# A change to a kernel

A Trainium2 kernel in Tile. Each change is traced through the code before it is run; then its result is given, and at the end why.

## The inputs

From the reference program:

~~~python
D_MODEL = 1024
BATCH = 1
SEQ = 1024
DEPTH = 1
D_FF = 2816
HEAD_DIM = 64
NSA_HEADS = 8
NSA_KV_GROUPS = 2
NSA_HPG = NSA_HEADS // NSA_KV_GROUPS
CMP_BLOCK = 32
CMP_STRIDE = 16
CMP_HIDDEN = 256
SEL_BLOCK = 64
SEL_TOP_N = 16
SEL_Q_BLOCK = 64
WINDOW = 512
WIN_Q_BLOCK = 128
FOX_HEADS = 8
FOX_Q_BLOCK = 128
MEM_LEN = 256
MEM_HEADS = 4
MEM_HEAD_DIM = D_MODEL // MEM_HEADS
NUM_BUCKETS = 32
MAX_DISTANCE = 128
RMS_EPS = 1e-6
NEG_INF = -1e30
FORCE_BONUS = 1e4
NSA_Q = NSA_HEADS * HEAD_DIM
NSA_KV = NSA_KV_GROUPS * HEAD_DIM
FOX_W = FOX_HEADS * HEAD_DIM
IN_SPLITS = (NSA_Q, NSA_KV, NSA_KV, NSA_KV, NSA_KV, NSA_KV, NSA_KV, 3 * NSA_HEADS,
             FOX_W, FOX_W, FOX_W, FOX_HEADS, D_MODEL, D_MODEL)
IN_WIDTH = NSA_Q + 6 * NSA_KV + 3 * NSA_HEADS + 3 * FOX_W + FOX_HEADS + 2 * D_MODEL
kernel_name = 'hybrid_nsa_fox_macaron'
~~~

The reference program's inputs, by name, type and shape:

~~~text
x: float32 [1, 1024, 1024]
mem: float32 [1, 256, 1024]
rel_bias_table: float32 [32, 8]
ffn1_norm: float32 [1, 1024]
ffn1_w_gate: float32 [1, 1024, 2816]
ffn1_w_up: float32 [1, 1024, 2816]
ffn1_w_down: float32 [1, 2816, 1024]
mix_norm: float32 [1, 1024]
mix_w_in: float32 [1, 1024, 4896]
mix_b_forget: float32 [1, 8]
cmp_pos_k: float32 [1, 32, 64]
cmp_pos_v: float32 [1, 32, 64]
cmp_k_w1: float32 [1, 2048, 256]
cmp_k_w2: float32 [1, 256, 64]
cmp_v_w1: float32 [1, 2048, 256]
cmp_v_w2: float32 [1, 256, 64]
w_up_nsa: float32 [1, 512, 1024]
w_up_fox: float32 [1, 512, 1024]
mix_w_out: float32 [1, 1024, 1024]
mem_q_norm: float32 [1, 1024]
mem_kv_norm: float32 [1, 1024]
mem_w_q: float32 [1, 1024, 1024]
mem_w_kv: float32 [1, 1024, 2048]
mem_w_o: float32 [1, 1024, 1024]
ffn2_norm: float32 [1, 1024]
ffn2_w_gate: float32 [1, 1024, 2816]
ffn2_w_up: float32 [1, 1024, 2816]
ffn2_w_down: float32 [1, 2816, 1024]
final_norm: float32 [1024]
~~~

## The kernel

This version passes the check below. Parts that the changes do not touch are left out, as marked.

~~~python
import math
from contextlib import ExitStack
import numpy as np
import concourse.bass as bass
import concourse.tile as tile
from concourse import mybir
from concourse.masks import make_identity
F32 = mybir.dt.float32
F32R = mybir.dt.float32r
BF16 = mybir.dt.bfloat16
AF = mybir.ActivationFunctionType
ALU = mybir.AluOpType
# ... lines 13 to 15 left out
P = 128
S = 1024
D = 1024
NT = S // P
KC = D // P
# ... lines 21 to 25 left out
_OFF = dict(qn=0, kc=512, vc=640, ks=768, vs=896, kw=1024, vw=1152, g=1280, qf=1304, kf=1816,
            vf=2328, f=2840, ga=2848, gb=3872)
VW = 288
RVL = 384
def _pack(a):
    units, index = [], {}
    def add(key, u):
        u = u.reshape(P, -1)
        if u.shape[1] < 1024:
            u = np.concatenate([u, np.zeros((P, 1024 - u.shape[1]), np.float32)], 1)
        index[key] = len(units)
        units.append(u)
    def col(key, w, c0, n=P):
        add(key, w[:, c0:c0 + n].reshape(-1, P, n).transpose(1, 0, 2))
    def ffn(n):
        for c in range(NFF):
            col(("g" + n, c), a[f"ffn{n}_w_gate"][0], c * P)
            col(("u" + n, c), a[f"ffn{n}_w_up"][0], c * P)
            add(("d" + n, c), a[f"ffn{n}_w_down"][0][c * P:(c + 1) * P])
    kv = a["mem_w_kv"][0]
    for c in range(8):
        col(("mk", c), kv, c * P)
    for ch in range(2):
        for j in range(4):
            add(("mv", ch, j), kv[j * 256:(j + 1) * 256, D + ch * 512:D + ch * 512 + 512]
                .reshape(2, P, 512).transpose(1, 0, 2))
    ffn("1")
    w = a["mix_w_in"][0]
    for n in ("kc", "vc", "ks", "kw"):
        col((n, 0), w, _OFF[n])
# ... lines 56 to 64 stand in the diff
    for n in ("k", "v"):
        for j in range(4):
            add(("c" + n, j), a[f"cmp_{n}_w1"][0][j * 512:(j + 1) * 512].reshape(4, P, 256).transpose(1, 0, 2))
    for n, k in (("ua", "w_up_nsa"), ("ub", "w_up_fox")):
        for c in range(4):
            add((n, c), a[k][0][:, c * 256:(c + 1) * 256].reshape(4, P, 2, P).transpose(1, 2, 0, 3))
    for n, k in (("wo", "mix_w_out"), ("mo", "mem_w_o")):
        for b in range(2):
            for ch in range(2):
                for j in range(2):
                    add((n, b, ch, j), a[k][0].reshape(2, 2, 2, P, D)[j, :, b, :, ch * 512:ch * 512 + 512].transpose(1, 0, 2))
    for c in range(8):
        col(("mq", c), a["mem_w_q"][0], c * P)
    ffn("2")
    return units, index
# ... lines 80 to 94 left out
def _arrays(inputs):
# ... lines 96 to 98 left out
    arrays = {
        "x": a["x"][0].reshape(NT, P, D),
        "mem": a["mem"][0].reshape(2, P, D),
        "w": np.stack(units),
        "gains": np.stack([a[n].reshape(D) for n in _NORMS]),
        "gmem": a["mem_kv_norm"].reshape(KC, P).T,
        "tbl": a["rel_bias_table"],
        "bf": a["mix_b_forget"].reshape(1, 8),
        "pos": np.stack([a["cmp_pos_" + n][0].reshape(16, P).T for n in "kv"]),
        "w2": np.stack([a[f"cmp_{n}_w2"][0].reshape(2, P, 64).transpose(1, 0, 2) for n in "kv"]),
# ... lines 109 to 121 left out
class Op:
    def __init__(self, on, run, after, uses, rank, delay, table):
        self.on, self.run, self.after, self.uses = on, run, after, uses
# ... lines 125 to 127 left out
        for a in after:
            a.heirs.append(self)
        for u in uses:
            u.users += 1
class Plan:
# ... lines 133 to 139 left out
    def op(self, on, run, reads=(), writes=(), rank=0.0, delay=0.0, table=None, hold=()):
        after, uses = {}, {}
        acc = [(x, False) for x in reads] + [(x, True) for x in writes]
        acc = [(x if isinstance(x, tuple) else (x, None), w) for x, w in acc]
        for (b, key), w in acc:
# ... lines 145 to 152 left out
        o = Op(on, run, list(after.values()), list(uses.values()), rank, delay, table)
        for (b, key), w in acc:
            if w:
                b.log = [e for e in b.log if key is not None and e[0] != key]
            b.log.append((key, o, w))
        self.ops.append(o)
# ... lines 159 to 178 left out
    def order(self, eps=60.0):
# ... lines 180 to 183 left out
        while len(done) < len(self.ops):
# ... lines 185 to 188 left out
            for o in ready:
# ... lines 190 to 192 left out
                for e in o.on:
# ... lines 194 to 196 left out
                    starts.append((t, o.rank, e, o))
# ... lines 198 to 206 left out
            for u in o.uses:
                pool, cap = self.caps[u.tag]
                if not u.open:
                    u.open, u.since = True, t
                    u.slot = self.pools[pool].pop(0)[1]
                    cap.pop(0)
                u.users -= 1
                u.until = max(u.until, o.end + 200.0)
                if not u.users:
                    for f in (self.pools[pool], cap):
                        f.append((u.until, u.slot))
# ... lines 218 to 225 left out
        return sorted(done, key=lambda o: o.start)
# ... lines 227 to 241 left out
class Halves:
# ... lines 243 to 248 left out
    def bufs(self, hf, k):
        return [self.t[hf][s][k // 2] for s in range(2)]
    def at(self, hf, k, a=0, b=512):
        return [self.t[hf][s][k // 2]()[:, (k % 2) * 512 + a:(k % 2) * 512 + b] for s in range(2)]
class Forms:
# ... lines 254 to 260 left out
    def bufs(self, i, k):
        return [self.t[i][s][k // 2] for s in range(2)]
    def at(self, i, k):
        return [self.t[i][s][k // 2]()[:, (k % 2) * 512:(k % 2) * 512 + 512] for s in range(2)]
class Block:
# ... lines 266 to 284 left out
    def buf(self, tag, dtype=F32):
        pool = TAGS[tag][0]
        n = {"u": 1024, "h": 512, "ps": 512, "sm": 8}[pool]
        return Buf(tag, lambda slot: self.pools[pool].tile([P, n], dtype, name=tag, tag=f"{pool}{slot}", bufs=1))
    def dram(self, shape, name):
        t = self.dr.tile(shape, F32, name=name)
        return Buf(None, lambda _: t)
# ... lines 292 to 298 left out
    def pe(self, ns, run, reads, writes):
        self.plan.op({"PE": ns}, lambda _: run(), reads, writes, self.r)
        self.r += ns * self.rate / 1000
    def act(self, n, run, reads, writes, count=1, sbuf=False, acc=False, table=None, rank=None, hold=()):
        ns = 0.833 * n + 53 * count + sbuf * 40 + 93 * acc
        self.plan.op({"ACT": ns}, lambda _: run(), reads, writes, self.r if rank is None else rank, table=table,
                     hold=hold)
    def dve(self, ns, run, reads, writes, rank=None, delay=0.0):
        self.plan.op({"DVE": ns}, lambda _: run(), reads, writes, self.r if rank is None else rank, delay)
    def pool(self, ns, run, reads, writes, rank=None):
        self.plan.op({"POOL": ns}, lambda _: run(), reads, writes, self.r if rank is None else rank)
    def dma(self, nbytes, run, reads, writes, rank=None):
        self.plan.op({"SP": max(60.0, nbytes / 350.0)}, lambda _: run(), reads, writes,
                     self.r if rank is None else rank, 2000.0)
    def mm3(self, out, a, b, first, last, more=False):
        mm = self.nc.tensor.matmul
        mm(out, a[0], b[0], start=first, stop=False, skip_group_check=more)
        mm(out, a[0], b[1], start=False, stop=False, skip_group_check=more)
        mm(out, a[1], b[0], start=False, stop=last, skip_group_check=more)
    def tr(self, out, src):
        k = src.shape[0]
        self.nc.tensor.transpose(out, src, self.ident[0:k, 0:k])
    def split(self, n, src, hi, lo, reads, wh, wl, scale=None, count=1, rank=None, sbuf=False):
        nc = self.nc
        sc = scale if callable(scale) else lambda: scale
        def f():
            for s, h in zip(src(), hi()):
                if scale is None:
                    nc.scalar.copy(h, s)
                else:
                    nc.scalar.activation(h, s, AF.Copy, scale=sc())
        def g():
            for s, h, l in zip(src(), hi(), lo()):
                if scale is None:
                    nc.vector.tensor_sub(l, s, h.bitcast(F32))
                else:
                    nc.vector.scalar_tensor_tensor(l, s, sc(), h.bitcast(F32), op0=ALU.mult, op1=ALU.subtract)
        self.act(n, f, reads, wh, count=count, rank=rank, sbuf=sbuf, hold=[b[0] if isinstance(b, tuple) else b for b in wl])
        self.dve(1.04 * n + 70 * count, g, list(reads) + list(wh), wl, rank=rank)
    def weight(self, key, lead=14.0, parts=1):
        nc = self.nc
        r = self.r - lead
        if key in self.kept:
            parts = [self.buf("w", F32R) for _ in range(2)]
            for b, d in zip(parts, self.kept[key]):
                self.dma(524288, lambda b=b, d=d: nc.sync.dma_start(b().bitcast(F32), d()), [d], [b], r)
            return parts
        raw, hi, lo = self.buf("wr"), self.buf("w", F32R), self.buf("w", F32R)
        if parts > 1:
            n = 1024 // parts
            for j in range(parts):
                cut = lambda b, j=j: [b()[:, j * n:j * n + n]]
                self.dma(4 * P * n, lambda c=cut, j=j: nc.sync.dma_start(c(raw)[0], self.io["w"][self.index[key]][:, j * n:j * n + n]),
                         [], [(raw, j)], r + 2 * j)
                self.split(n, lambda c=cut: c(raw), lambda c=cut: c(hi), lambda c=cut: c(lo), [(raw, j)], [(hi, j)], [(lo, j)],
                           rank=r + 4, sbuf=True)
            return hi, lo
        self.dma(524288, lambda: nc.sync.dma_start(raw(), self.io["w"][self.index[key]]), [], [raw], r)
        self.act(1024, lambda: nc.scalar.copy(hi(), raw()), [raw], [hi], sbuf=True, rank=r + 4, hold=[lo])
        self.dve(1135, lambda: nc.vector.tensor_sub(lo(), raw(), hi().bitcast(F32)), [raw, hi], [lo], rank=r + 4)
        return hi, lo
    def ahead_of(self, keys, r0, r1):
        r = self.r
        for n, key in enumerate(keys):
# ... lines 363 to 367 left out
    def gain(self, name, lead=20.0):
# ... lines 369 to 373 left out
    def wake(self, n):
        ps = self.buf("T4")
        def run():
            for _ in range(n):
                self.tr(ps()[:, 0:P], self.ident)
# ... lines 379 to 383 left out
        key = lambda j: j if parts > 1 else None
# ... lines 385 to 398 left out
    def norm_T(self, x, g, put, writes, key):
        xn = self.buf("xn")
        self.rms(x, g, xn, slack=1000.0)
        for j in range(2):
            ps = self.buf("T")
            def tr(ps=ps, j=j):
                for q in range(4):
                    self.tr(ps()[:, q * P:(q + 1) * P], xn()[:, (4 * j + q) * P:(4 * j + q + 1) * P])
# ... lines 407 to 411 left out
    def norm_into(self, x, g, H, t):
        hf, off = t // 4, (t % 4) * P
        put = lambda s, k: H.t[hf][s][k // 2]().rearrange("p (k t) -> p k t", k=2)[:, :, off:off + P]
        self.norm_T(x, g, put, lambda s, j: H.t[hf][s][2 * j:2 * j + 2], t % 4)
    def proj(self, key, hT, evac, lead=14.0):
        w = self.weight(key, lead)
        for hf in range(2):
            ps = self.buf("mm")
            for k in range(KC):
                def run(hf=hf, k=k, ps=ps):
                    self.mm3(ps(), [z()[:, k * P:(k + 1) * P] for z in w], hT.at(hf, k), k == 0, k == KC - 1)
                self.pe(681, run, list(w) + hT.bufs(hf, k), [ps])
            evac(hf, ps)
# ... lines 425 to 429 left out
    def left_sums(self, key0, key1, lead=12.0):
        nc = self.nc
        raw = [self.buf("wa") for _ in range(2)]
        for b, key in zip(raw, (key0, key1)):
# ... lines 434 to 451 left out
    def seven(self, key0, key1, F, use, apart=False):
# ... lines 453 to 455 left out
        vt = self.buf("vt")
        v, d = lambda: vt()[:, 0:512], lambda: vt()[:, 512:1024]
        def product(i, bank, first):
            w = make(i)
            for k in range(4):
                def run(k=k):
                    self.mm3(bank(), [w()[:, s * 512 + k * P:s * 512 + (k + 1) * P] for s in range(2)], F.at(i, k),
                             first and k == 0, k == 3, not first)
# ... lines 464 to 486 left out
    def norm_forms(self, x, g, F, t):
        nc, off, half = self.nc, (t % 4) * P, t // 4
# ... lines 489 to 491 left out
        for j in range(2):
            ps = self.buf("T4")
            def tr(ps=ps, j=j):
                for q in range(4):
                    self.tr(ps()[:, q * P:(q + 1) * P], xn()[:, (4 * j + q) * P:(4 * j + q + 1) * P])
# ... lines 497 to 504 left out
        part = lambda ij: F.raw[4 * ij[1] + t % 4]()[:, ij[0] * 512:ij[0] * 512 + 512]
# ... lines 506 to 522 left out
    def mix_pairs(self, F, pairs, ahead, between=lambda n: None):
        nc = self.nc
        def maker(keys):
# ... lines 526 to 532 left out
            def use(i, j, view, reads):
                d, gate = dst[i], keys[i][0] in ("ga", "gb")
# ... lines 535 to 552 left out
    def plain(self, F):
        hT = Halves(self, "h", F)
# ... lines 555 to 562 left out
    def load_rows(self, name, e, lead=8.0, rank=None):
# ... lines 564 to 574 left out
    def load_q(self, name, Q, hi_at, lead=14.0):
# ... lines 576 to 584 left out
    def ffn_up(self, n, F, between={}):
        nc, H = self.nc, NFF // 2
        gd = {i: self.dram([H, P, 512], f"gd{n}_{i}") for i in self.LEFT}
        def parts(c):
            sg = [self.buf("sg") for _ in range(2)]
            at = lambda i, j, sg=sg: sg[i]()[:, j * 512:j * 512 + 512]
            def gate(i, j, view, reads, sg=sg, at=at):
                self.act(512, lambda: nc.scalar.activation(at(i, j), view(), AF.Silu), reads, [(sg[i], j)], table="silu")
# ... lines 593 to 601 left out
            for i, parts in self.LEFT.items():
                src = [(sg[ji[1]], ji[0]) for ji in parts[:2]]
                part = lambda ji, at=at: at(ji[1], ji[0])
# ... lines 605 to 641 left out
        def load(i, k, m, lead=10.0):
# ... lines 643 to 669 left out
    def out_ahead(self, name, forms, r0, r1):
        r = self.r
        work = [(i, k) for i in forms for k in (0, 2)]
# ... lines 673 to 680 left out
        def load(i, k, m, lead=10.0):
# ... lines 682 to 689 left out
    def blocks_out(self, H, load, x, done, scale):
# ... lines 691 to 696 left out
        def stage(i, bank, first, evac):
            def one(k, q, t, g, w):
                def run():
                    self.mm3(bank[t](), [b()[:, q * 512 + t * P:q * 512 + (t + 1) * P] for b in g],
                             [b()[:, q * 512:q * 512 + 512] for b in w], first and k == 0, k == H - 1, not first)
# ... lines 702 to 740 left out
    def memory_kv(self, lead):
# ... lines 742 to 751 left out
        for j in range(4):
            ps = self.buf("T4")
            for q in range(2):
                k = 2 * j + q
                def tr(k=k, q=q, ps=ps):
                    for t, m in enumerate(ms):
                        self.tr(ps()[:, q * 256 + t * P:q * 256 + t * P + P], m()[:, k * P:k * P + P])
# ... lines 759 to 778 left out
        ps = self.buf("T")
        self.plan.op({"PE": 450}, lambda _, ps=ps: nc.tensor.matmul(ps()[:, 0:256], one()[:, 0:P], dg()[:, 0:256], start=True, stop=True),
                     [dg, one], [ps], late)
        self.act(256, lambda ps=ps: nc.scalar.copy(rb()[:, 0:256], ps()[:, 0:256]), [ps], [rb], rank=late)
# ... lines 783 to 786 left out
        at = lambda k, a, b: [mT[s][k // 4]()[:, (k % 4) * 256 + a:(k % 4) * 256 + b] for s in range(2)]
        def keys(c):
            w, ps, kt = self.weight(("mk", c), MK[c], 1 if c else 2), self.buf("mm"), self.buf("cc", F32R)
            for k in range(KC):
                def run(k=k):
                    self.mm3(ps()[:, 0:256], [z()[:, k * P:(k + 1) * P] for z in w], at(k, 0, 256), k == 0, k == KC - 1)
# ... lines 793 to 798 left out
        def values(ch):
# ... lines 800 to 805 left out
            for j in range(4):
                w = self.weight(("mv", ch, j))
                for t in range(2):
                    def run(j=j, t=t, w=w):
                        for q in range(2):
                            k = 2 * j + q
                            self.mm3(pv[t](), at(k, t * P, t * P + P), [z()[:, q * 512:q * 512 + 512] for z in w],
                                     k == 0, k == KC - 1)
                    self.pe(1362, run, list(w) + [mT[s][j // 2] for s in range(2)], [pv[t]])
            for t in range(2):
                vt = [self.buf("cc", F32R) for _ in range(2)]
# ... lines 817 to 822 left out
    def compress(self):
# ... lines 824 to 843 left out
        def chain(wi, which):
# ... lines 845 to 853 left out
            for half in range(2):
                flat = self.buf("flat")
                view = lambda flat=flat: flat().rearrange("p (a g n) -> p a g n", g=2, n=64)
                for g in range(2):
                    def add(g=g, half=half, v=view, kc=kc, pos=pos):
                        src = kc[g]().rearrange("p (n a two) -> p a two n", a=8, two=2)
                        nc.vector.tensor_tensor(v()[:, :, g, 0:63], src[:, :, 0, half:half + 63],
                                                pos()[:, 8 * half:8 * half + 8].unsqueeze(2).to_broadcast([P, 8, 63]), op=ALU.add)
# ... lines 862 to 867 left out
            for j in range(4):
                w1 = self.weight(("c" + which, j))
                def run(j=j, w1=w1, fl=fl, ph=ph):
                    for q in range(4):
                        a = 4 * j + q
                        self.mm3(ph()[:, 0:256], [z()[:, (a % 8) * P:(a % 8 + 1) * P] for z in fl[a // 8]],
                                 [z()[:, q * 256:(q + 1) * 256] for z in w1], a == 0, a == 15)
# ... lines 875 to 885 left out
            self.dve(340, lambda u=u, v=v: nc.vector.scalar_tensor_tensor(u(), u(), 1.0, v(), op0=ALU.add, op1=ALU.mult),
                     [(vu, 0)], [(vu, 1)], delay=1400.0)
            pt = self.buf("T")
            def tr(u=u, pt=pt):
                for q in range(2):
                    self.tr(pt()[:, q * P:(q + 1) * P], u()[:, q * P:(q + 1) * P])
            self.pe(218, tr, [(vu, 1)], [pt])
            ht = self.buf("cs", F32R)
            self.split(256, lambda pt=pt: [pt()[:, 0:256]], lambda ht=ht: [ht()[:, 0:256]], lambda ht=ht: [ht()[:, 256:512]],
                       [pt], [(ht, 0)], [(ht, 1)], scale=0.5)
            wv = lambda q, w2=w2: [w2()[:, s * P + q * 64:s * P + q * 64 + 64] for s in range(2)]
            hv = lambda q, a, b, ht=ht: [ht()[:, s * 256 + q * P + a:s * 256 + q * P + b] for s in range(2)]
            if which == "k":
                po = self.buf("mm")
                def run(po=po, wv=wv, hv=hv):
                    for q in range(2):
                        self.mm3(po()[0:64, 0:P], wv(q), hv(q, 0, P), q == 0, q == 1)
                self.pe(650, run, [w2, ht], [po])
                at = [(g, slice(64 * e, 64 * e + 64)) for g in range(2) for e in range(2)]
                def out(po=po, at=at):
                    for g, e in at:
                        nc.scalar.copy(kcc[g]()[e, 0:64], po()[0:64, 64 * g:64 * g + 64])
# ... lines 908 to 912 left out
            else:
                for g in range(2):
                    po = self.buf("mm")
                    def run(g=g, po=po, wv=wv, hv=hv):
                        for q in range(2):
                            self.mm3(po()[0:64, 0:64], hv(q, 64 * g, 64 * g + 64), wv(q), q == 0, q == 1)
                    self.pe(650, run, [w2, ht], [po])
                    for a in range(2):
                        v, yes = vcs[a][g], slice(64 * a, 64 * a + 64)
                        self.split(64, lambda po=po: [po()[0:64, 0:64]], lambda v=v, yes=yes: [v()[yes, 0:64]],
                                   lambda v=v, yes=yes: [v()[yes, 64:P]], [po], [(v, 0)], [(v, 1)])
        return [lambda: chain(0, "k"), lambda: chain(1, "v")]
    def bias_rows(self):
# ... lines 926 to 932 left out
        ps = self.buf("mm")
# ... lines 934 to 936 left out
        row = self.dram([1, 8 * RVL], "rvrow")
        self.rv = self.dram([P, 8 * RVL], "rv")
        self.dma(12288, lambda: nc.sync.dma_start(row().rearrange("o (h u) -> (o h) u", u=RVL), neg()[0:8, 0:RVL]), [neg], [row])
        self.dma(1572864, lambda: nc.sync.dma_start(self.rv(), row().to_broadcast([P, 8 * RVL])), [row], [self.rv])
    def small_columns(self, hT, V):
        nc = self.nc
        self.gate = self.keep([P, NT, 24], "gate")
        area = self.buf("area")
        gf = lambda: area()[:, 0:NT * 32].rearrange("p (t n) -> p t n", n=32)
        ws = [self.weight(("sv", j)) for j in range(3)]
        for t in range(NT):
            ps = self.buf("mm")
            off = (t % 4) * P
            for j, (k0, k1) in enumerate(((0, 3), (3, 6), (6, 8))):
                def run(t=t, k0=k0, k1=k1, off=off, ps=ps):
                    for k in range(k0, k1):
                        w = [z()[:, (k - k0) * VW:(k - k0 + 1) * VW] for z in ws[k0 // 3]]
                        self.mm3(ps()[:, 0:VW], hT.at(t // 4, k, off, off + P), w, k == 0, k == KC - 1)
                self.pe(400 * (k1 - k0), run, list(ws[j]) + sum([hT.bufs(t // 4, k) for k in range(k0, k1)], []), [ps])
            v4 = lambda s, t=t: [V[j // 2][j % 2]()[:, t * P + 64 * s:t * P + 64 * s + 64] for j in range(4)]
            vb = [(V[j // 2][j % 2], t // 4) for j in range(4)]
            self.split(256, lambda ps=ps: [ps()[:, 64 * j:64 * j + 64] for j in range(4)], lambda v=v4: v(0), lambda v=v4: v(1),
                       [ps], vb, vb, count=4)
            self.act(32, lambda t=t, ps=ps: nc.scalar.copy(gf()[:, t, :], ps()[:, 2 * P:VW]), [ps], [(area, t)])
        gate = self.gate
        self.act(192, lambda: nc.scalar.activation(gate(), gf()[:, :, 0:24], AF.Tanh, scale=0.5), [area], [gate], table="exp")
        def fin():
            nc.vector.tensor_scalar(gate(), gate(), 0.5, 0.5, op0=ALU.mult, op1=ALU.add)
            nc.vector.tensor_scalar_mul(gate()[:, 0, 0:8], gate()[:, 0, 0:8], self.rowmask)
        self.dve(400, fin, [], [gate])
        self.forget(area, gf)
    def forget(self, area, gf):
# ... lines 969 to 978 left out
        def one():
            nc.vector.tensor_tensor(z(), gf()[:, :, 24:32], bf().unsqueeze(1).to_broadcast([P, NT, 8]), op=ALU.add)
# ... lines 981 to 998 left out
        ps, pt, one = self.buf("mm"), self.buf("mm"), self.ones(self.r)
# ... lines 1000 to 1005 left out
        self.pe(110, lambda: self.tr(pt()[0:64, 0:P], cs()[:, 0:64]), [cs], [pt])
        self.dve(210, lambda: nc.vector.tensor_copy(ct()[0:64, 0:P], pt()[0:64, 0:P]), [pt], [ct])
        self.cd = self.dram([8, S], "cd")
        self.dma(32768, lambda: nc.sync.dma_start(self.cd().rearrange("h (b p) -> (h b) p", p=P), ct()[0:64, 0:P]), [ct], [self.cd])
    def proj_q(self, key, hT, Q, hi_at, **k):
        def evac(hf, ps):
            sl = slice(hf * 512, hf * 512 + 512)
            for e in range(2):
                h0 = hi_at[e]
                self.split(512, lambda e=e: [ps()[64 * e:64 * e + 64, :]], lambda e=e, h0=h0: [Q[e]()[h0:h0 + 64, sl]],
                           lambda e=e, h0=h0: [Q[e]()[64 - h0:128 - h0, sl]], [ps], [(Q[e], hf)], [(Q[e], hf)], scale=-0.125)
        self.proj(key, hT, evac, **k)
    def proj_k(self, key, hT, K1, K2, **k):
        nc = self.nc
        def evac(hf, ps):
            sl = slice(hf * 512, hf * 512 + 512)
            for e in range(2):
                src = lambda e=e: ps()[64 * e:64 * e + 64, :]
                def copies(e=e, src=src):
                    for a in (0, 64):
                        nc.scalar.copy(K1[e]()[a:a + 64, sl], src())
                self.act(1024, copies, [ps], [(K1[e], hf)], count=2)
                def rest(e=e, src=src):
                    nc.vector.tensor_sub(K2[e]()[0:64, sl], src(), K1[e]()[0:64, sl].bitcast(F32))
                def again(en, e=e, src=src):
                    if en == "DVE":
                        nc.vector.tensor_sub(K2[e]()[64:P, sl], src(), K1[e]()[64:P, sl].bitcast(F32))
                    else:
                        nc.scalar.copy(K2[e]()[64:P, sl], K2[e]()[0:64, sl].bitcast(F32))
# ... lines 1035 to 1054 stand in the diff
        def evac(hf, ps):
            t = self.buf("t")
            self.act(512, lambda: nc.scalar.activation(t(), ps(), AF.Tanh, scale=0.5), [ps], [t], table="exp")
            self.dma(262144, lambda: nc.sync.dma_start(self.gd[name][c]()[:, hf * 512:hf * 512 + 512], t()),
                     [t], [(self.gd[name][c], hf)])
        self.proj(key, hT, evac, **k)
    def group(self, kind, i, nb, r, Q, K1, K2, V, bias, out, unit, last=True, k0=0, tri=False, edge=False, extra=None, gate=None):
        nc = self.nc
        mm = nc.tensor.matmul
        rank = self.r
        pe = lambda ns, run, reads, writes: self.plan.op({"PE": ns}, lambda _: run(), reads, writes, rank)
        keys = lambda bs, b: [(x, h) for x in bs for h in range((b + 3) // 4)]
        p, m, l = [self.buf("p") for _ in range(2)], [self.buf("sm") for _ in range(2)], self.buf("sm")
        total = 0.0
        row = [nb[e] * P for e in range(2)]
        for e in range(2):
# ... lines 1071 to 1073 left out
            for j, (b, w) in enumerate(pieces):
                end = j == len(pieces) - 1
                st = self.buf("s")
                def scores(e=e, b=b, w=w, st=st):
                    q = Q[e]()[:, i[e] * P:(i[e] + 1) * P]
                    c = w * P
                    ks = slice((k0 + b) * P, (k0 + b) * P + c)
                    mm(st()[:, 0:c], q, K1()[:, ks], start=True, stop=False)
                    mm(st()[:, 0:c], q, K2()[:, ks], start=False, stop=True)
# ... lines 1083 to 1090 left out
                def biased(e=e, b=b, w=w, j=j, st=st):
                    at = b * P if kind == "fox" else S - row[e] + b * P
                    add = self.edge[:, 0:w * P] if edge and not j else bias[e]()[:, at:at + w * P]
                    self.ttr_min(p[e]()[:, b * P:(b + w) * P], st()[:, 0:w * P], add,
# ... lines 1095 to 1100 left out
        def over():
            nc.vector.reciprocal(l()[:, 0:2], l()[:, 0:2])
            if gate is not None:
                nc.vector.tensor_mul(l()[:, 0:2], l()[:, 0:2], gate())
        self.dve(100 if gate is None else 240, over, [self.gate] if gate else [], [l], rank)
# ... lines 1106 to 1118 left out
        def put(v, y, stop=False, to=slice(0, 256)):
            mm(pv()[:, to], v, y, start=unit["fresh"], stop=stop)
            unit["fresh"] = False
        for j, (b0, n) in enumerate(banks):
            pt, hi, lo = self.buf("T"), self.buf("pt", F32R), self.buf("pt", F32R)
            cols = [(b, e) for b in range(n) for e in range(2) if b0 + b < nb[e]]
            size = len(cols) * P
            def tr(b0=b0, cols=cols, pt=pt):
                for k, (b, e) in enumerate(cols):
                    self.tr(pt()[:, k * P:(k + 1) * P], p[e]()[:, (b0 + b) * P:(b0 + b + 1) * P])
            pe(109 * len(cols), tr, p, [pt, self.turn])
            cut = lambda x, w=size: [x()[:, 0:w]]
            self.split(size, lambda x=pt, c=cut: c(x), lambda x=hi, c=cut: c(x), lambda x=lo, c=cut: c(x),
                       [pt], [hi], [lo], rank=rank)
            if extra and j == len(banks) - 1:
                pe(240, lambda: [put(extra[1](), y()) for y in extra[2]], extra[0], [pv])
            def prod(b0=b0, n=n, j=j, hi=hi, lo=lo, size=size):
                for b in range(n):
                    v, w = V()[:, (k0 + b0 + b) * P:(k0 + b0 + b + 1) * P], min(256, size - b * 256)
                    stop = last and j == len(banks) - 1 and b == n - 1
                    for y in (hi, lo):
                        put(v, y()[:, b * 256:b * 256 + w], stop and y is lo, slice(256 - w, 256))
            pe(120 * len(cols), prod, [hi, lo] + keys([V], k0 + b0 + n), [pv])
            total += 229 * len(cols)
        if last:
            t, (oc, key) = self.buf("t"), out
            def halves():
                for j in range(2):
                    nc.scalar.copy(t()[0:64, j * 256:j * 256 + 256], pv()[64 * j:64 * j + 64, 0:256])
            def add():
                if kind == "fox":
                    nc.gpsimd.tensor_add(oc()[r:r + 64, i[0] * P:i[0] * P + 256], t()[0:64, 0:256], t()[0:64, 256:512])
                else:
                    for e in range(2):
                        nc.gpsimd.tensor_add(oc()[64 * e:64 * e + 64, i[0] * P:i[0] * P + P],
                                             t()[0:64, e * P:e * P + P], t()[0:64, 256 + e * P:256 + e * P + P])
            self.act(512, halves, [pv], [t], count=2, rank=rank)
            self.pool(740 if kind == "fox" else 980, add, [t], [(oc, key)], rank)
        self.r += total * self.rate / 1000
    def blocks_rows(self, c, Q, kcc, be):
        nc, out, zs = self.nc, [self.buf("zt", F32R) for _ in range(2)], []
        z = self.buf("zz")
        for e in range(2):
            ps, m, l = self.buf("mm"), self.buf("sm"), self.buf("sm")
# ... lines 1163 to 1170 left out
            def biased(e=e, ps=ps, rows=rows):
                w = be()[:, e * P + 56:e * P + 120]
                w = bass.AP(tensor=w.tensor, offset=w.offset, ap=[w.ap[0], [-8, 8], [1, 64]])
                nc.vector.tensor_tensor(rows(), ps().rearrange("p (i c) -> p i c", c=64), w, op=ALU.add)
# ... lines 1175 to 1179 left out
            self.dve(602, lambda l=l, rows=rows: nc.vector.tensor_reduce(l()[:, 0:8], rows(), axis=AX, op=ALU.add), [(z, e)], [l])
            def over(l=l, h=2 * c + e):
                nc.vector.reciprocal(l()[:, 0:8], l()[:, 0:8])
                nc.vector.tensor_mul(l()[:, 0:8], l()[:, 0:8], self.gate()[:, :, h])
            self.dve(300, over, [self.gate], [l])
            self.dve(602, lambda l=l, rows=rows, wide=wide: nc.vector.tensor_tensor(rows(), rows(), wide(l), op=ALU.mult), [l], [(z, e)])
        for j in range(2):
            ps = self.buf("T")
            def tr(j=j, ps=ps):
                for k in range(2):
                    for e in range(2):
                        at = e * 512 + (2 * j + k) * P
                        self.tr(ps()[:, (2 * k + e) * P:(2 * k + e + 1) * P], z()[:, at:at + P])
            self.pe(436, tr, [z], [ps])
            self.split(512, lambda ps=ps: [ps()], lambda j=j: [out[j]()[:, 0:512]], lambda j=j: [out[j]()[:, 512:1024]], [ps],
                       [(out[j], 0)], [(out[j], 1)])
        return out
    def ttr_min(self, out, a, b, init, acc):
        self.nc.vector.tensor_tensor_reduce(out=out, in0=a, in1=b, op0=ALU.add, op1=ALU.min,
                                            scale=1.0, scalar=init, accum_out=acc)
    def side(self, r0, r1, work):
        d = (r1 - r0) / max(1, len(work))
        for n, f in enumerate(work):
            self.r, self.rate = r0 + n * d, d / 10.9
            f()
        self.r, self.rate = r1, 1.0
    def attention(self, hT, kcs, Q, K, V):
# ... lines 1207 to 1213 stand in the diff
        def fox_set(j, at):
            s, r, work = dict(Q=u("Q"), K1=u("K1"), K2=u("K2"), V=u("V")), self.r, []
            self.r = at
            if ("kf", j) in self.raw:
# ... lines 1218 to 1224 stand in the diff
                work.append(lambda: self.proj_q(("qf", j), hT, s["Q"], (0, 64)))
            self.r = r
            return s, work
        def finish(c, oc):
            if c == 7:
                self.oc.append(oc)
                return
            d = self.dram([P, S], f"od{c}")
            self.dma(524288, lambda: nc.sync.dma_start(d(), oc()), [oc], [d])
            self.oc.append(d)
        for c in range(4):
            r0 = self.r
            bias, be = [self.buf("b") for _ in range(2)], self.buf("be")
            self.r = r0 - 6
            self.bias_tile(c, bias, be)
            if c == 1:
                for n, k in zip(("ks", "kw"), K):
                    self.r = r0 + KLATE
                    self.load_k((n, 0), *k, (1,))
            g, h = c // 2, 2 * c
            self.r = r0 - ZLEAD
            zt = self.blocks_rows(c, Q, kcs[0][g], be)
            if c < 3:
                Qn, h0, work = u("Q"), 64 * ((c + 1) // 2), []
                self.r = r0 + 45.0
                self.load_q(("qn", c + 1), Qn, (h0, h0))
# ... lines 1251 to 1257 stand in the diff
            for i in range(NT):
                k0, unit = max(0, i - 4), {}
                com = dict(kind="nsa", i=(i, i), r=64 * g, Q=Q, unit=unit, bias=bias, out=(oc, i))
                self.group(nb=(i + 1, i + 1), K1=K[0][0][g], K2=K[0][1][g], V=V[0][g], last=False,
                           gate=lambda i=i, h=h: self.gate()[:, i, 8 + h:10 + h], **com)
                t, at, vc = zt[i // 4], (i // 2 % 2) * 256, kcs[1][i % 2][g]
                self.group(nb=(i + 1 - k0,) * 2, K1=K[1][0][g], K2=K[1][1][g], V=V[1][g], k0=k0, edge=i >= 4,
                           extra=([t, vc], vc, [lambda s=s, t=t, at=at: t()[:, s * 512 + at:s * 512 + at + 256] for s in range(2)]),
                           gate=lambda i=i, h=h: self.gate()[:, i, 16 + h:18 + h], **com)
            self.rate = 1.0
            finish(c, oc)
            self.side(r0, r1, work)
            if c < 3:
                Q = Qn
        for j in range(4):
            r0, cur, work = self.r, fox, []
            if j < 3:
                fox, work = fox_set(j + 1, r0 + FLOAD[1])
            else:
                work = self.combine_a()
            work += gate(GATES[4 + j])
            r1 = r0 + 27.0 + 10.9 * len(work)
            self.r, self.rate = r0, (r1 - r0) / 27.0
            oc = self.buf("oc")
            for e in range(2):
                cb = self.buf("b")
                self.dma(524288, lambda j=j, e=e, cb=cb: nc.sync.dma_start(cb(), self.cd()[2 * j + e:2 * j + e + 1, :].to_broadcast([P, S])),
                         [self.cd], [cb], self.r - 6)
                for m in range(4):
                    self.group("fox", (2 * m, 2 * m + 1), (2 * m + 1, 2 * m + 2), 64 * e, [cur["Q"][e]] * 2, cur["K1"][e],
                               cur["K2"][e], cur["V"][e], [cb, cb], (oc, (e, m)), {}, tri=True)
            self.rate = 1.0
            finish(4 + j, oc)
            self.side(r0, r1, work)
# ... lines 1292 to 1307 left out
    def heads_out(self, c):
        nc, src = self.nc, self.oc[c]
# ... lines 1310 to 1315 left out
        self.split(1024, lambda: [raw()], lambda: [o[0]()], lambda: [o[1]()], [raw], [o[0]], [o[1]])
        return o
    def up(self, name, gname, c, o, w, put):
# ... lines 1319 to 1321 left out
        for hf in range(2):
            sl = slice(hf * 512, hf * 512 + 512)
            ps = self.buf("mm")
            for k in range(4):
                def run(k=k, ps=ps, sl=sl):
                    at = ((c % 2) * 4 + k) * P
                    self.mm3(ps(), [z()[:, at:at + P] for z in w], [z()[:, sl] for z in o[k]], k == 0, k == 3)
                self.pe(681, run, list(w) + o[k], [ps])
            dst, wr, more = put(hf)
            self.dve(602, lambda ps=ps, sl=sl, dst=dst: nc.vector.scalar_tensor_tensor(
                dst(), tg()[:, sl], 1.0, ps(), op0=ALU.add, op1=ALU.mult), [ps, tg], wr)
            more()
    def combine_a(self):
        self.va = [self.buf("va") for _ in range(8)]
        o = []
        def part(j):
            if not j:
                o.extend(self.heads_out(c) for c in range(4))
            w = self.weight(("ua", j))
            for c in (2 * j, 2 * j + 1):
                self.up("ua", "ga", c, o, w, lambda hf, c=c: (
                    lambda: self.va[c]()[:, hf * 512:hf * 512 + 512], [(self.va[c], hf)], lambda: None))
        return [lambda j=j: part(j) for j in range(4)]
    def left_forms(self, Y, q, part, bufs, late):
        nc = self.nc
        for i, parts in Forms.LEFT.items():
            src, rank = [bufs(*ab) for ab in parts[:2]], self.r + late.get(i, 0.0)
            if len(parts) == 1:
                val, rd = lambda parts=parts: part(*parts[0]), src
            else:
                t = self.buf("fs")
                self.sum_on(512, t, lambda parts=parts: part(*parts[0]), lambda parts=parts: part(*parts[1]), parts[2], src, [t], rank)
# ... lines 1354 to 1356 left out
            self.split(512, lambda val=val: [val()], lambda to=to, cut=cut: cut(to[0]), lambda to=to, cut=cut: cut(to[1]), rd,
                       [(to[0], q % 2)], [(to[1], q % 2)], sbuf=True, rank=rank)
    def combine_b(self):
# ... lines 1360 to 1362 left out
        for q in range(4):
            w = self.weight(("ub", q))
# ... lines 1365 to 1368 left out
            for b in range(2):
                c = 2 * q + b
                def put(hf, c=c, b=b, at=at, key=key):
                    va, sl = self.va[c], slice(hf * 512, hf * 512 + 512)
                    y = lambda: at(hf, b)
                    def more():
                        def add(en):
                            (nc.gpsimd if en == "POOL" else nc.vector).tensor_add(y(), y(), va()[:, sl])
                        self.plan.op({"DVE": 603, "POOL": PADD}, add, [(va, hf)], [key(hf, b)], self.r)
# ... lines 1378 to 1381 left out
    def cross(self, F):
        nc = self.nc
        Y, kept = Forms(self, "F"), {}
        out = [[self.dram([P, 2, 512], f"or{hf}{h}") for h in range(4)] for hf in range(2)]
        def queries(h):
            q = []
            for c in range(2 * h, 2 * h + 2):
                raw, hl, d = self.buf("kr"), [self.buf("q", F32R) for _ in range(2)], self.raw["mq", c]
                for hf in range(2):
                    sl = slice(hf * 512, hf * 512 + 512)
                    self.dma(262144, lambda raw=raw, d=d, sl=sl: nc.sync.dma_start(raw()[:, sl], d()[:, sl]), [(d, hf)], [(raw, hf)])
                    self.split(512, lambda raw=raw, sl=sl: [raw()[:, sl]], lambda hl=hl, sl=sl: [hl[0]()[:, sl]],
                               lambda hl=hl, sl=sl: [hl[1]()[:, sl]], [(raw, hf)], [(hl[0], hf)], [(hl[1], hf)], scale=-0.0625, sbuf=True)
                q.append(hl)
            return q
        def head(h):
            kt, vt, qs = self.buf("kv", F32R), self.buf("kv", F32R), queries(h)
            raw = [self.buf("or") for _ in range(2)]
            for j in range(2):
# ... lines 1401 to 1403 left out
                self.dma(262144, lambda j=j: nc.sync.dma_start(
                    vt()[:, j * 512:j * 512 + 512].bitcast(F32).rearrange("p (s n) -> p s n", s=2),
                    self.vd[h // 2][j]()[:, :, (h % 2) * 256:(h % 2) * 256 + 256]), [self.vd[h // 2][j]], [(vt, j)], self.r - 12)
            for hf in (1, 0):
                pts = [self.buf("T") for _ in range(2)]
                for q in range(4):
                    tok = slice((4 * hf + q) * P, (4 * hf + q + 1) * P)
# ... lines 1411 to 1428 left out
                    def tr(p=p, q=q, pts=pts):
                        for b in range(2):
                            self.tr(pts[b]()[:, q * P:(q + 1) * P], p()[:, b * P:(b + 1) * P])
                    self.pe(218, tr, [p], [(x, q) for x in pts])
                pt = []
# ... lines 1434 to 1438 left out
                for j in range(2):
# ... lines 1440 to 1446 left out
                    def copy(en, j=j, po=po, o=o):
                        (nc.scalar.copy if en == "ACT" else nc.vector.tensor_copy)(o()[:, j * 512:j * 512 + 512], po())
# ... lines 1449 to 1469 left out
    def run(self):
        nc, io = self.nc, self.io
        xd = [self.dram([P, D], f"xd{t}") for t in range(NT)]
        self.gd = {n: [self.dram([P, S], f"{n}{c}") for c in range(8)] for n in ("ga", "gb")}
        self.raw = {}
        late = [4, 5, 6, 7, 0, 1, 2, 3]
        def load(src, reads=None, order=range(NT), lead=16.0):
            x = [self.buf("x") for _ in range(NT)]
            for j, t in enumerate(order):
                self.dma(524288, lambda t=t: nc.sync.dma_start(x[t](), src(t)), [reads[t]] if reads else [], [x[t]],
                         self.r - lead + j if type(lead) is float else lead[j])
# ... lines 1481 to 1492 left out
        values = [keys.pop(), keys.pop()][::-1]
# ... lines 1494 to 1498 left out
        x = load(lambda t: io["x"][t], order=late, lead=XR)
        F = Forms(self, "F")
# ... lines 1501 to 1509 left out
        self.ahead_of([(n, c) for c in range(4) for n in ("vf", "qf") if n not in FOX] + [("ga", c) for c in range(2, 8)]
                      + [("gb", c) for c in range(2 * NB, 8 - FIRST)], *WAT)
        gd = self.ffn_up("1", F, {2: values[0], 3: values[1]})
        x = []
        self.r += 170.0
        F = Forms(self, "F")
        F.kept = [self.dram([P, 4, 512], f"kept{j}") for j in range(2)]
# ... lines 1517 to 1521 left out
        V = [[self.buf("V", F32R) for _ in range(2)] for _ in range(2)]
        Q = [self.buf("Q", F32R) for _ in range(2)]
        pairs = [(("ga", 0), ("ga", 1)), (("kc", 0), ("vc", 0)), (("ks", 0), ("kw", 0)),
                 (("qn", 0), ("qn", 1)), (("qn", 2), ("qn", 3))] + [(("gb", 2 * j), ("gb", 2 * j + 1)) for j in range(NB)]
# ... lines 1526 to 1535 left out
        self.small_columns(hT2, V)
        chains[1]()
        for n, k in zip(("ks", "kw"), K):
            self.load_k((n, 0), *k, (0,))
        self.load_q(("qn", 0), Q, (0, 0))
        for _ in range(G0):
            self.proj_gate(self.gates.pop(0), hT2)
        self.attention(hT2, self.compressed, Q, K, V)
# ... lines 1544 to 1547 left out
        F = Forms(self, "F")
# ... lines 1549 to 1555 left out
        F = Forms(self, "F")
# ... lines 1557 to 1573 left out
        def second(t, out):
# ... lines 1575 to 1581 left out
            def rstd():
                nc.gpsimd.tensor_scalar_add(st()[:, 2:3], st()[:, 1:2], EPS)
                nc.gpsimd.tensor_tensor(st()[:, 3:4], st()[:, 0:1], st()[:, 2:3], op=ALU.add)
# ... lines 1585 to 1589 left out
            held.append(scale)
        def last(t, out):
# ... lines 1592 to 1598 left out
            held.pop()((st, 0))
            self.pool(300, lambda: nc.gpsimd.tensor_scalar_add(st()[:, 2:3], st()[:, 1:2], EPS), [(st, 1)], [(st, 2)])
            def rstd():
                nc.gpsimd.tensor_tensor(st()[:, 3:4], st()[:, 0:1], st()[:, 2:3], op=ALU.add)
# ... lines 1603 to 1609 left out
        self.load_x = lambda order: load(lambda t: xd[t](), xd, order=order)
        self.ffn_down("2", gd, x, final)
        for o in self.plan.order():
            o.run(o.engine)
GLEAD = 20.0
OGAIN = 45.0
OUTB, MOAT = (1, 3, 4, 2, 6, 5, 7), (200.0, 440.0)
HLATE = {1: 0.0, 3: 5.0, 4: 10.0, 2: 20.0, 6: 30.0, 5: 40.0, 7: 50.0}
ZLATE = {4: 4.0, 1: 14.0, 2: 22.0, 6: 30.0, 7: 40.0}
XLATE = {4: 4.0, 1: 14.0, 2: 22.0, 6: 30.0, 7: 40.0}
CAHEAD = 4
OUTA, WOAT = (1, 3, 4, 5, 2, 6, 7), (20.0, 140.0)
FLATE = {3: 27.0, 4: 31.0, 1: 37.0, 6: 43.0, 7: 47.0}
FOX, FLOAD = ("kf",), (52.0, 27.0)
# ... lines 1624 to 1630 stand in the diff
KLATE, ZLEAD = 45.0, 11.0
CLAG, CRATE, CEND, KEEP = 11.0, 1.4, 40.0, 3
LATER = {4: 6.0, 2: 9.0, 1: 14.0, 6: 7.0, 7: 22.0}
def build(nc, arrays, index):
    import concourse.tile as _tile
    io = {}
    for name, a in arrays.items():
        io[name] = nc.dram_tensor(f"in_{name}_dram", a.shape, mybir.dt.from_np(a.dtype), kind="ExternalInput").ap()
    io["out"] = nc.dram_tensor("out_0_dram", (NT, P, D), F32, kind="ExternalOutput").ap()
    with _tile.TileContext(nc) as tc, ExitStack() as ctx, tc.manual_schedule():
        Block(ctx, tc, io, index).run()
    return {f"in_{n}_dram": a for n, a in arrays.items()}
def kernel(**inputs):
    import concourse.bacc as _bacc
# ... lines 1645 to 1649 left out
    return r.results[0]["out_0_dram"].reshape(1, S, D)
~~~

## The check

Each version is built for the chip and then run in the instruction-level simulator with its race detector on. The run must end, and the outputs must be finite and agree with the reference within bounds. A version can fail by a data race, a semaphore race, a deadlock, NaN or inf, wrong values, a read of memory that it has not written, or a refusal by the build. The simulator fills memory that was never written with NaN and refuses most reads of bytes that still belong to an earlier tile. Tile gives a tile its slot at its first write; tiles of one tag take their slots in the order in which the code first writes them, while other ready work may be reordered; a deadlock over slots is found when the kernel is built.

## Change 1, to the kernel above

~~~diff
--- before.py
+++ after.py
@@ -56,9 +56,11 @@
     small = np.concatenate([w[:, _OFF[n]:_OFF[n] + k] for n, k in (("vs", P), ("vw", P), ("g", 24), ("f", 8))], 1)
     for j, (k0, k1) in enumerate(((0, 3), (3, 6), (6, 8))):
         add(("sv", j), small[k0 * P:k1 * P].reshape(-1, P, VW).transpose(1, 0, 2))
-    for n in ("qn", "qf", "kf", "vf"):
+    for n in ("qn", "qf", "kf"):
         for c in range(4):
             col((n, c), w, _OFF[n] + c * P)
+    for j in range(4):
+        add(("vf", j), w[2 * j * P:2 * (j + 1) * P, _OFF["vf"]:_OFF["vf"] + 512].reshape(2, P, 512).transpose(1, 0, 2))
     for n in ("ga", "gb"):
         for c in range(8):
             col((n, c), w, _OFF[n] + c * P)
@@ -1035,20 +1037,35 @@
                 self.dve(602, rest, [ps, (K1[e], hf)], [(K2[e], hf)])
                 self.plan.op({"DVE": 602, "ACT": 520}, again, [ps, (K1[e], hf)], [(K2[e], hf)], self.r)
         self.proj(key, hT, evac, **k)
-    def proj_v(self, key, hT, V, **k):
-        nc = self.nc
-        def evac(hf, ps):
-            vt, pt = self.buf("t"), self.buf("mm")
-            self.act(512, lambda: nc.scalar.copy(vt(), ps()), [ps], [vt])
-            def tr():
-                for q in range(4):
-                    self.tr(pt()[:, q * P:(q + 1) * P], vt()[:, q * P:(q + 1) * P])
-            self.pe(436, tr, [vt], [pt])
+    def values_fox(self, hT):
+        nc = self.nc
+        self.vf = d = self.dram([8, P, S], "vf")
+        def part(n):
+            ps, ts = [self.buf("mm") for _ in range(2)], (2 * n, 2 * n + 1)
+            for j in range(4):
+                w = self.weight(("vf", j), GLEAD)
+                for t, b in zip(ts, ps):
+                    def run(j=j, t=t, b=b, w=w):
+                        off = (t % 4) * P
+                        for q in range(2):
+                            k = 2 * j + q
+                            self.mm3(b(), hT.at(t // 4, k, off, off + P), [z()[:, q * 512:q * 512 + 512] for z in w], k == 0, k == KC - 1)
+                    self.pe(1370, run, list(w) + hT.bufs(t // 4, 2 * j), [b])
+            for t, b in zip(ts, ps):
+                v = self.buf("kr", F32R)
+                at = lambda s, v=v: [v().rearrange("p (h n) -> p h n", n=P)[:, :, 64 * s:64 * s + 64]]
+                self.split(512, lambda b=b: [b().rearrange("p (h n) -> p h n", n=64)], lambda at=at: at(0), lambda at=at: at(1),
+                           [b], [(v, 0)], [(v, 1)])
+                self.dma(524288, lambda t=t, v=v: nc.sync.dma_start(
+                    d().rearrange("h p (t n) -> p h t n", n=P)[:, :, t, :], v().bitcast(F32).rearrange("p (h n) -> p h n", n=P)),
+                    [v], [(d, t)])
+        return [lambda n=n: part(n) for n in range(4)]
+    def load_v(self, V, j):
+        for hf in range(2):
             for e in range(2):
-                v = lambda s, e=e: [V[e]()[:, hf * 512:hf * 512 + 512].rearrange("p (t n) -> p t n", n=P)[:, :, 64 * s:64 * s + 64]]
-                self.split(256, lambda e=e: [pt().rearrange("p (q h d) -> p q h d", h=2, d=64)[:, :, e, :]],
-                           lambda v=v: v(0), lambda v=v: v(1), [pt], [(V[e], hf)], [(V[e], hf)])
-        self.proj(key, hT, evac, **k)
+                sl = slice(hf * 512, hf * 512 + 512)
+                self.dma(262144, lambda e=e, sl=sl: self.nc.sync.dma_start(V[e]()[:, sl].bitcast(F32), self.vf()[2 * j + e][:, sl]),
+                         [(self.vf, t) for t in range(4 * hf, 4 * hf + 4)], [(V[e], hf)])
     def proj_gate(self, key, hT, **k):
         nc = self.nc
         name, c = key
@@ -1207,7 +1224,7 @@
         nc = self.nc
         gates = self.gates
         u = lambda tag, n=2: [self.buf(tag, F32R) for _ in range(n)]
-        self.oc = []
+        self.oc, values = [], self.values_fox(hT)
         def gate(n):
             keys = [gates.pop(0) for _ in range(min(n, len(gates)))]
             return [lambda k=k: self.proj_gate(k, hT, lead=GLEAD) for k in keys]
@@ -1218,7 +1235,8 @@
                 self.load_k(("kf", j), s["K1"], s["K2"], (0, 1))
             else:
                 work.append(lambda: self.proj_k(("kf", j), hT, s["K1"], s["K2"]))
-            work.append(lambda: self.proj_v(("vf", j), hT, s["V"], lead=GLEAD))
+            self.load_v(s["V"], j)
+            self.r = at
             if ("qf", j) in self.raw:
                 self.load_q(("qf", j), s["Q"], (0, 64))
             else:
@@ -1251,7 +1269,7 @@
                 self.r = r0
             else:
                 fox, work = fox_set(0, r0 + FLOAD[0])
-            work += gate(GATES[c])
+            work += [values.pop(0) for _ in range(VALS[c])] + gate(GATES[c])
             r1 = r0 + 51.0 + 10.9 * len(work)
             self.r, self.rate = r0, (r1 - r0) / 51.0
             oc = self.buf("oc")
@@ -1624,7 +1642,7 @@
 WAT = 160.0, 430.0
 MRANK, MK = 9.0, (21.0, 21.0, 20.0, 16.0, 16.0, 14.0, 14.0, 16.0)
 XR, XN = (-14.0, -10.0, -6.0, -2.0, 11.0, 14.0, 17.0, 20.0), (0.0, 5.0, 12.0, 15.0, 16.0, 21.0, 28.0, 32.0)
-GATES = (3, 3, 2, 0, 0, 0, 0, 0)
+GATES, VALS = (2, 2, 1, 0, 1, 1, 1, 0), (1, 1, 2, 0)
 MLATE = {3: 17.0, 4: 17.0, 1: 25.0, 6: 29.0, 7: 33.0}
 FIRST = 2
 G0, AHEAD, MAHEAD, NB = 0, 2, 2, 2
~~~

### Trace

1. The diff, hunk by hunk.
 - `_pack`: the four `vf` units change from column blocks to pairs of K chunks, `("vf", j)`, each holding 256 rows by 512 columns.
 - `proj_v` is replaced by `values_fox`, which uses tags `mm`, `w` and `kr` and a new DRAM tensor `vf` [8, 128, 1024], and by `load_v`, which DMAs into `V`.
 - `attention`: `values` is made at the start.
 - `fox_set`: the `proj_v` work item becomes a direct `load_v`, followed by `self.r = at`.
 - The NSA loop pops `VALS[c]` parts into `work`.
 - Constants: `GATES` is redistributed and `VALS` is new.

2. Packing. `w[2*j*P:2*(j+1)*P, 2328:2840]` is [256, 512]. After `reshape(2, P, 512).transpose(1, 0, 2)` it is [128, 2, 512], and `add` flattens that to [128, 1024], the width of every unit. Column q*512+m on partition p is row (2j+q)*128+p, output column m. `_OFF["f"]` is 2840, so the slice ends exactly at the next field. The keys are still ("vf", 0..3), so `ahead_of`, which lists ("vf", c) for c in 0..3, finds them in the index. Its body is left out. The visible consumer in `weight` reads `self.kept[key]` without popping and as whole 1024-column tiles. Loading each key four times, once per part, is therefore allowed, and a column layout does not matter there.

3. The product in `part(n)`. For n=0, ts=(0, 1). At j=0, t=0, off=0, k is 0 and 1. `hT.at(0, k, 0, 128)` gives hi and lo [128 model rows, 128 tokens] as the stationary operand. The moving operand is `z()[:, q*512:q*512+512]`, model rows of chunk k. The output is [128 tokens, 512], one whole 2 KiB bank of FP32. For n=3, t=7: half 1, off=384, slice 384:512 inside the half. The last j=3, q=1 gives k=7 = KC-1, the stop.
 Could the two open accumulations clear each other? The Trainium skill's PSUM page says a first matmul clears the bits of its own 2 KiB bank only. `ps` is two `mm` Bufs, and `buf` makes each a 512-float tile, so they sit in two banks. Within one bank only k==0 starts. Closed.
 The declared reads `hT.bufs(t // 4, 2 * j)` name `t[hf][s][j]`, and chunk 2j+1 maps to the same index, so both chunks are covered.

4. The evacuation. `v` is a `kr` tile. Is it 1024 wide? `cross` slices a `kr` tile with `sl` up to 1024, so it comes from the 1024 pool. Hi is `v` viewed as [128, 8, 128][:, :, 0:64], lo takes 64:128, and the source bank is viewed as [128, 8, 64]. Shapes agree. All 8*128 columns are written by the pair, so no NaN byte reaches the DMA.
 Engines: ACT copies PSUM to SBUF. DVE subtracts with one PSUM and one SBUF input, within the one-PSUM-input limit. In `split`, `g` is declared to read the bank and hi, so it follows `f`. The DMA reads `[v]` unkeyed, after both halves.

5. The store. `d().rearrange("h p (t n) -> p h t n", n=P)[:, :, t, :]` is [128, 8, 128] with a contiguous last dim of 512 bytes. The SBUF side has the same dims, partition first, and no later dim steps partitions. Different t write disjoint columns. The destination is DRAM, names each element once, and no cast is involved because the source is bitcast to F32. An SP-issued plain copy is legal.

6. The load and its layout. `self.vf()[2*j+e][:, sl]` is [128, 512] for head 2j+e. Column t*128+m holds hi for m<64 and lo for m≥64, on partition = token within t. The removed code built `V[e]` as `(t n)` with s=0 in 0:64 and s=1 in 64:128 after a transpose that put tokens on partitions, with head e of pair j. Identical bytes, so `prod`'s `V()[:, (k0+b0+b)*P:...]` still sees hi|lo per key block. The writes keep the key `(V[e], hf)`, which `keys([V], ...)` reads.

7. Are all writers of `vf` recorded before the readers? `Plan.op` builds `after` from the log at creation, so creation order decides. `VALS=(1, 1, 2, 0)`: c=0 creates part 0 in `side`, c=1 part 1, c=2 parts 2 and 3. `fox_set(0, ...)` runs in the else branch at c=3, after the `side` call of c=2. At that point (d, 0..7) are all logged. `load_v` reads t in 0..3 for hf=0 and 4..7 for hf=1, matching the columns it takes. A late part would have left NaN in DRAM; there is none. For j=1..3 the loads come later still. The order on the machine comes from Tile's tracking and the DMA completion semaphore, not from the SP queue.

8. Gates. Old `GATES` sum to 3+3+2=8; new ones to 2+2+1+0+1+1+1+0=8. `gate` pops at most what remains, so the total is the same. `combine_a` reads the `ga` tensors, and its parts are created in `side` at j=3. Gates for j=0, 1, 2 are created in those iterations, and GATES[7] is 0. All writers precede. Does the later gate work use a dead `hT`? `proj_q(("qf", j), hT, ...)` already reads `hT` in the work of j=0..2 unless `qf` is in `self.raw`; in either case the planner counts a Buf's users at creation, so the slot stays held.

9. Slots. `part` holds two `mm` banks over four weights. Could a neighbour hold `w` while waiting on `mm`, with `part` the reverse? A gate `proj` that holds a bank already has its two `w` tiles, since its first matmul reads both; it finishes, evacuates and frees. The two first runs of `part` use the same weight, so both banks open on it. `values` in `memory_kv` uses a similar shape, two `pv` accumulators fed by four weights. The caps in `TAGS` are left out, so a cycle in `order` cannot be excluded by count, but no printed line forms one.
 `kr`: the bank waits for a `kr` tile; among the other `kr` holders are raw loads waiting for a `Q` slot, and those wait on an earlier set of queries. Set c+1 is loaded with `self.r` at r0+45, less the lead, when set c-1 has been planned to completion. No visible cycle.

10. `V` slots. `fox_set(0)` now opens `V` by DMA at rank r0+52 of c=3. The NSA tiles of g=0 are last used at c=1 and their slots return then, so two are free. Later sets double up in the slots that NSA leaves. The `t` and `mm` tiles of `proj_v` go away, which relieves those tags.

11. Names. `self.vf` is assigned in `values_fox` before any `load_v`. The closures bind `t`, `v`, `b`, `w` and `at` as defaults. No remaining printed line calls `proj_v`.

12. Weighing. Layout, indices, accumulation and creation order all close. The riskiest new access is the `load_v` read of `vf`, closed by `VALS=(1, 1, 2, 0)`, which creates every part before c=3, and by the reads `(self.vf, t)`. What remains is a slot cycle in the planner, through unseen caps. The forecast is a pass.

Verdict before the run: it passes the check (chance of passing: 85 in 100).

### Result

The version passed the check. It also gave the right result on a Trainium2 chip.

## Why change 1 passed

A near version produced NaN or inf:

~~~text
NonfiniteError: vf_243 has 32768 nan elements, 50%
~~~

From that version to this one:

~~~diff
--- before.py
+++ after.py
@@ -1236,5 +1236,4 @@
             else:
                 work.append(lambda: self.proj_k(("kf", j), hT, s["K1"], s["K2"]))
-            self.r = at + VLATE
             self.load_v(s["V"], j)
             self.r = at
@@ -1644,5 +1643,5 @@
 MRANK, MK = 9.0, (21.0, 21.0, 20.0, 16.0, 16.0, 14.0, 14.0, 16.0)
 XR, XN = (-14.0, -10.0, -6.0, -2.0, 11.0, 14.0, 17.0, 20.0), (0.0, 5.0, 12.0, 15.0, 16.0, 21.0, 28.0, 32.0)
-GATES, VALS, VLATE = (3, 2, 0, 0, 1, 1, 1, 0), (0, 1, 2, 1), 0.0
+GATES, VALS = (2, 2, 1, 0, 1, 1, 1, 0), (1, 1, 2, 0)
 MLATE = {3: 17.0, 4: 17.0, 1: 25.0, 6: 29.0, 7: 33.0}
 FIRST = 2
~~~

The weak point is the order in which `vf` is written and read. `Plan.op` takes a read's predecessors from the log as it stands when the op is created, so a store created later cannot hold an earlier load back. `VALS` in the passing version is `(1, 1, 2, 0)`: parts 0, 1 and then 2 and 3 are created by `side` at c=0, 1 and 2. `fox_set(0, ...)` at c=3 then creates `load_v` with all eight `(d, t)` stores already logged. This rule is read from the code: `Op` gets its `after` list when it is created, and the log is appended to after that; the lines that search the log, 145 to 152, are left out.

The near version has `(0, 1, 2, 1)`. By c=2 only parts 0 to 2 exist, so t=0 to 5 are logged. At c=3 `load_v` is created by `fox_set` before `side` creates part 3, the writer of t=6 and 7. The `hf=1` load covers t=4 to 7, which is 128 × 512 = 65536 elements. Of these, t=6 and 7 are 128 × 256 = 32768, the 50% NaN that the message reports on `vf_243`. The message names no instruction, so that the `hf=1` load is the one is likely. `VLATE` is 0.0 there, so `at + VLATE` equals `at`. Both `GATES` tuples sum to 8.

The trace in hindsight. Step 7 decided it, by counting which parts exist before c=3 and saying that a late part "would have left NaN in DRAM", which the near version's run shows. Steps 9 and 10 rested on left-out lines: the caps in `TAGS` are not printed, and the account of when `Q` and `V` slots return is partly a guess. Step 2 also leaned on the left-out body of `ahead_of`. The build and the simulator pass settle the slot doubt for this version, and the chip run gave the right result.

To carry over. When work that writes a DRAM tensor is spread over loop trips and dependencies come from a log in creation order, count that every writer is created before the first reader is created; a reader made in the same trip before the last writer gets no edge to it.
